# A change to a kernel

A Trainium2 kernel in raw Bass. Each change is traced through the code before it is run; then its result is given, and at the end why.

## The inputs

From the reference program:

~~~python
D_MODEL = 1024
BATCH = 1
SEQ = 2048
DEPTH = 1
DEC_BATCH = 8
DEC_SEQ = 4
PAST_LEN = 1024
PAGE_SIZE = 128
HEAD_DIM = 64
HEADS_PER_GROUP = 4
WINDOWS = (128, 512, 2048)
DILATIONS = (1, 4, 16)
N_HEADS = HEADS_PER_GROUP * len(WINDOWS)
ATTN_W = N_HEADS * HEAD_DIM
ATTN_OUT_W = HEADS_PER_GROUP * HEAD_DIM
BLOCK = 128
POOL_WINDOWS = (2, 4, 8, 16)
POOL_GROUPS = len(POOL_WINDOWS)
POOL_GW = 128
POOL_W = POOL_GROUPS * POOL_GW
POOL_STATE = max(POOL_WINDOWS) - 1
N_EXPERT_GROUPS = 4
EXPERTS_PER_GROUP = 8
N_EXPERTS = N_EXPERT_GROUPS * EXPERTS_PER_GROUP
TOP_K = 2
D_EXPERT = 512
MOE_BLOCK = 128
IN_W = 3 * ATTN_W + POOL_W + 2 * D_MODEL
NEG = -1e30
EPS = 1e-6
kernel_name = "hybrid_dilated_pool_hmoe_step"
_drawn_inputs = setup_inputs
def setup_inputs(seed: int = 0) -> dict:
    key = jax.random.key(seed)
    ks = iter(jax.random.split(key, 32))
    def nrm(shape, scale=1.0):
        return jax.random.normal(next(ks), shape, jnp.float32) * scale
    inp = {}
    inp['x_prompt'] = nrm((BATCH, SEQ, D_MODEL))
    inp['x_sample'] = nrm((DEC_BATCH, DEC_SEQ, D_MODEL))
    for w in WINDOWS:
        lb = min(w, PAST_LEN)
        inp['cache_k_w%d' % w] = nrm((DEC_BATCH, lb, HEADS_PER_GROUP, HEAD_DIM))
        inp['cache_v_w%d' % w] = nrm((DEC_BATCH, lb, HEADS_PER_GROUP, HEAD_DIM))
    inp['state_pool'] = nrm((DEC_BATCH, POOL_STATE, POOL_W))
    inp['ln1'] = 1.0 + nrm((D_MODEL,), 0.02)
    inp['w_in'] = nrm((D_MODEL, IN_W), D_MODEL ** -0.5)
    inp['q_gain'] = 1.0 + nrm((N_HEADS, HEAD_DIM), 0.02)
    inp['k_gain'] = 1.0 + nrm((N_HEADS, HEAD_DIM), 0.02)
    inp['pool_lin'] = nrm((POOL_GROUPS, POOL_GW, POOL_GW), POOL_GW ** -0.5)
    inp['pool_scale'] = 1.0 + nrm((POOL_W,), 0.02)
    inp['w_pa'] = nrm((ATTN_OUT_W, D_MODEL), ATTN_OUT_W ** -0.5)
    inp['w_pb'] = nrm((POOL_W, D_MODEL), POOL_W ** -0.5)
    inp['w_o'] = nrm((D_MODEL, D_MODEL), D_MODEL ** -0.5)
    inp['ln2'] = 1.0 + nrm((D_MODEL,), 0.02)
    inp['w_rg'] = nrm((D_MODEL, N_EXPERT_GROUPS), D_MODEL ** -0.5)
    inp['b_rg'] = nrm((N_EXPERT_GROUPS,), 0.01)
    inp['w_re'] = nrm((D_MODEL, N_EXPERTS), D_MODEL ** -0.5)
    inp['b_re'] = nrm((N_EXPERTS,), 0.01)
    inp['w_gate'] = nrm((N_EXPERTS, D_MODEL, D_EXPERT), D_MODEL ** -0.5)
    inp['w_up'] = nrm((N_EXPERTS, D_MODEL, D_EXPERT), D_MODEL ** -0.5)
    inp['w_down'] = nrm((N_EXPERTS, D_EXPERT, D_MODEL), D_EXPERT ** -0.5)
    return inp
def setup_inputs(seed=0):
    import zlib
    import numpy as np
    out = dict(_drawn_inputs(seed))
    spreads = {}
    factors = {'q_gain': 6.253,
     'k_gain': 2.842,
     'pool_scale': 3.072,
     'b_rg': 17.379,
     'ln2': 3.197,
     'b_re': 8.0}
    for name, (base, spread) in spreads.items():
        noise = np.random.default_rng([zlib.crc32(name.encode()), seed]).standard_normal(out[name].shape)
        drawn = base * np.exp(spread * noise) if base else spread * noise
        out[name] = __import__('jax').numpy.asarray(drawn.astype(out[name].dtype))
    for name, factor in factors.items():
        out[name] = (out[name] * factor).astype(out[name].dtype)
    return out
~~~

## The kernel

This version passes the check below. Parts that the changes do not touch are left out, as marked.

~~~python
from contextlib import ExitStack
import concourse.bass as bass
from concourse import mybir
F32 = mybir.dt.float32
F32R = mybir.dt.float32r
I32 = mybir.dt.int32
U32 = mybir.dt.uint32
ACT = mybir.ActivationFunctionType
ALU = mybir.AluOpType
AX = mybir.AxisListType
P = 128
D = 1024
KC = D // P
SEQ, DEC_B, DEC_S = 2048, 8, 4
NS = DEC_B * DEC_S
TILES = SEQ // P + 1
ROWS = TILES * P
HD, HG = 64, 4
GW = HG * HD
NG = 3
AW = NG * GW
# ... lines 22 to 37 left out
def by_twos(eng, n, body, peeled=1):
    for t in range(2 * peeled):
        body(t, t % 2, t // 2)
    if n // 2 > peeled:
        with eng.Fori(peeled, n // 2) as j:
# ... lines 43 to 46 left out
def rows(t):
    return bass.ds(t * P, P)
def wait_apart(eng, sem, count, done):
    if not isinstance(count, int) or count > 0:
        eng.wait_ge(*done)
        eng.wait_ge(sem, count)
# ... lines 53 to 59 left out
    def sem(self, name):
        self.sems.append(self.ctx.enter_context(self.nc.semaphore(f"{self.stage}_{name}")))
        return self.sems[-1]
# ... lines 63 to 70 left out
def norm_and_turn(nc, x, ln1, ident_in, xT):
    with ExitStack() as ctx:
# ... lines 73 to 87 left out
        squared = m.sem("squared")
        rooted = m.sem("rooted")
        inverted = m.sem("inverted")
        normed = m.sem("normed")
        turns = m.sem("turns")
        hi_done = m.sem("hi_done")
        lo_done = m.sem("lo_done")
        stored = [m.pool_sem(f"stored{s}") for s in range(2)]
        block = m.block()
        @block.sync
        def _(sp):
            sp.dma_start(lnrow[:, :], ln1[None, :].partition_broadcast(P)).then_inc(consts_in, 16)
            sp.dma_start(ident[:, :], ident_in).then_inc(consts_in, 16)
            def load(t, s, k):
                if not (isinstance(t, int) and t < 2):
                    sp.wait_ge(normed, t - 1)
                sp.dma_start(xin[:, s, :], x[rows(t), :]).then_inc(x_in[s], 16)
            by_twos(sp, TILES, load)
        @block.gpsimd
        def _(pool):
            pool.memset(eps[:, :], EPS).then_inc(eps_set, 1)
            def store(t, s, k):
                pool.wait_ge(lo_done, t + 1)
                pool.dma_start(xT[t].rearrange("p a c n -> p a (c n)"), split[:, s, :, :].bitcast(F32)).then_inc(stored[s], 16)
            by_twos(pool, TILES, store)
            pool.wait_ge(stored[0], 16 * (TILES - TILES // 2))
            pool.wait_ge(stored[1], 16 * (TILES // 2))
        @block.scalar
        def _(act):
            act.wait_ge(eps_set, 1)
            def root(t, s, k):
                act.wait_ge(x_in[s], 16 * k + 16)
                if not (isinstance(t, int) and t < 2):
                    act.wait_ge(normed, t - 1)
                act.activation(junk[:, :], xin[:, s, :], ACT.Square, accum_out=ss[:, s:s + 1]).then_inc(squared, 1)
                act.wait_ge(squared, t + 1)
                act.activation(rms[:, s:s + 1], ss[:, s:s + 1], ACT.Sqrt, bias=eps[:, 0:1],
                               scale=1.0 / D).then_inc(rooted, 1)
            def step(t, s, k):
                if not (isinstance(t, int) and t == TILES - 1):
                    root(t + 1, 1 - s, k + s)
                act.wait_ge(turns, t + 1)
                if not (isinstance(t, int) and t < 2):
                    act.wait_ge(stored[s], 16 * k)
                act.activation(split[:, s, 0, :].rearrange("p (b n) -> p b n", b=2), turned[:, s, :, :],
                               ACT.Copy).then_inc(hi_done, 1)
            root(0, 0, 0)
            by_twos(act, TILES, step)
        @block.vector
        def _(dve):
            dve.wait_ge(consts_in, 32)
            def norm(t, s):
                dve.wait_ge(rooted, t + 1)
                dve.reciprocal(rstd[:, s:s + 1], rms[:, s:s + 1]).then_inc(inverted, 1)
                dve.wait_ge(inverted, t + 1)
                if not (isinstance(t, int) and t < 2):
                    dve.wait_ge(turns, t - 1)
                dve.scalar_tensor_tensor(xn[:, s, :], xin[:, s, :], rstd[:, s:s + 1], lnrow[:, :],
                                         ALU.mult, ALU.mult).then_inc(normed, 1)
            def step(t, s, k):
                if not (isinstance(t, int) and t == TILES - 1):
                    norm(t + 1, 1 - s)
                dve.wait_ge(hi_done, t + 1)
                dve.tensor_tensor(split[:, s, 1, :].rearrange("p (b n) -> p b n", b=2), turned[:, s, :, :],
                                  split[:, s, 0, :].bitcast(F32).rearrange("p (b n) -> p b n", b=2),
                                  ALU.subtract).then_inc(lo_done, 1)
            norm(0, 0)
            by_twos(dve, TILES, step)
        @block.tensor
        def _(pe):
            pe.wait_ge(consts_in, 32)
            def step(t, s, k):
                pe.wait_ge(normed, t + 1)
                if not (isinstance(t, int) and t < 2):
                    pe.wait_ge(lo_done, t - 1)
                for c in range(KC):
                    last = pe.transpose(turned[:, s, c // 4, (c % 4) * P:(c % 4 + 1) * P],
                                        xn[:, s, c * P:(c + 1) * P], ident[:, :])
                last.then_inc(turns, 1)
            by_twos(pe, TILES, step)
# ... lines 168 to 174 stand in the diff
        w_raw = m.sb("w_raw", [P, KC, D])
        w_hi = [m.sb(f"w_hi{i}", [P, KC, D], F32R) for i in range(2)]
        w_lo = [m.sb(f"w_lo{i}", [P, KC, D], F32R) for i in range(2)]
        xs = m.sb("xs", [P, 2, 2, KC, P], F32R)
        out = m.sb("out", [P, 2, D])
        sq = m.sb("sq", [P, AW])
        gain = m.sb("gain", [P, 2, AW])
        eps = m.sb("eps", [P, 1])
        ss = m.sb("ss", [P, heads])
        rms = m.sb("rms", [P, heads])
        rstd = m.sb("rstd", [P, heads])
        acc = m.ps("acc", [P, 2, 2, 512])
        consts_in = m.sem("consts_in")
        eps_set = m.sem("eps_set")
        w_first = [m.pool_sem(f"w_first{c}") for c in range(KC)]
        w_loaded = m.pool_sem("w_loaded")
        w_hi_done = m.sem("w_hi_done")
        w_lo_done = m.sem("w_lo_done")
        x_loaded = [m.sem(f"x_loaded{s}") for s in range(2)]
        copied = m.sem("copied")
        products = m.sem("products")
        squared = m.sem("squared")
        summed = m.sem("summed")
        rooted = m.sem("rooted")
# ... lines 199 to 221 stand in the diff
                by_twos(sp, TILES, load)
            sp.wait_ge(copied, 16 * (TILES - 1) * len(groups))
        @block.gpsimd
        def _(pool):
            pool.memset(eps[:, :], EPS).then_inc(eps_set, 1)
            def load_w(g):
                _, col, nb = groups[g]
                for c in range(KC):
                    if g:
                        pool.wait_ge(w_lo_done, KC * (g - 1) + c + 1)
                    pool.dma_start(w_raw[:, c, 0:2 * nb], w_in[c * P:(c + 1) * P, col:col + 2 * nb]).then_inc(w_loaded if g else w_first[c], 16)
            load_w(0)
            for g in range(len(groups)):
# ... lines 235 to 248 stand in the diff
                w, cs = width(g), bass.ds(c, 1)
                act.activation(w_hi[g % 2][:, cs, 0:w], w_raw[:, cs, 0:w], ACT.Copy).then_inc(w_hi_done, 1)
            act.wait_ge(eps_set, 1)
            for c in range(KC):
                act.wait_ge(w_first[c], 16)
                split_w(0, c)
# ... lines 255 to 270 stand in the diff
                by_twos(act, TILES, tile)
        @block.vector
        def _(dve):
            def split_w(g, c):
                w, cs = width(g), bass.ds(c, 1)
                dve.wait_ge(w_hi_done, c + (KC * g + 1))
                dve.tensor_tensor(w_lo[g % 2][:, cs, 0:w], w_raw[:, cs, 0:w], w_hi[g % 2][:, cs, 0:w].bitcast(F32),
                                  ALU.subtract).then_inc(w_lo_done, 1)
            dve.wait_ge(consts_in, 32)
            for c in range(KC):
                split_w(0, c)
# ... lines 282 to 300 stand in the diff
                    by_twos(dve, TILES, tile)
                elif g + 1 < len(groups):
                    for c in range(KC):
                        split_w(g + 1, c)
        @block.tensor
        def _(pe):
            for g, (name, _, nb) in enumerate(groups):
                hi, lo = w_hi[g % 2], w_lo[g % 2]
# ... lines 309 to 323 stand in the diff
def wait(eng, sem, count):
    if not isinstance(count, int) or count > 0:
        eng.wait_ge(sem, count)
def by_fours(eng, n, body, peel_last=False):
    for s in range(4):
        body(s, s, 0)
    with eng.Fori(1, n // 4 - peel_last) as j:
        for s in range(4):
            body(j * 4 + s, s, j)
    if peel_last:
        for s in range(4):
            body(n - 4 + s, s, n // 4 - 1)
def prompt_attention(nc, z, att, ident_in, bias_in):
    NB = SEQ // P
    steps = NB * NG
    with ExitStack() as ctx:
        m = Memory(nc, ctx, "attn")
        ident = m.sb("ident", [P, P])
        bias = m.sb("bias", [P, NG + 1, HG, 2 * P])
        bias1 = m.sb("bias1", [P, HG, 2 * P])
        q = m.sb("q", [P, 4, GW])
        k = m.sb("k", [P, 4, 2, GW])
        v = m.sb("v", [P, 4, 2, GW])
        qkT = m.sb("qkT", [P, 2, 6, P])
        sc = m.sb("sc", [P, 2, HG, 2 * P])
        pr = m.sb("pr", [P, 2, HG, 2 * P])
        prT = m.sb("prT", [P, 2, HG, 2, P])
        nmax = m.sb("nmax", [P, 4, HG])
        out = m.sb("out", [P, 4, HG, HD + 2])
        ps_turn = m.ps("turn", [P, 2, 512])
        ps_sc = m.ps("sc_ps", [P, HG, 2 * P])
        ps_prT = m.ps("prT_ps", [P, HG, 2, P])
        ps_o = m.ps("o_ps", [P, 2, 512])
        consts_in = m.sem("consts_in")
        qk_in = [m.sem(f"qk_in{s}") for s in range(4)]
        v_in = [m.sem(f"v_in{s}") for s in range(4)]
        qk_turned = m.sem("qk_turned")
        qk_copied = m.sem("qk_copied")
        scored = m.sem("scored")
        biased = m.sem("biased")
        maxed = m.sem("maxed")
        negated = m.sem("negated")
        exped = m.sem("exped")
        p_turned = m.sem("p_turned")
        p_copied_act = m.sem("p_copied_act")
        p_copied_dve = m.sem("p_copied_dve")
        weighted = m.sem("weighted")
        o_copied = m.sem("o_copied")
        stored = [m.pool_sem(f"stored{s}") for s in range(4)]
        block = m.block()
        def nk(g):
            return 1 if g == 2 else 2
        def view(name, g):
            a = z[name][:, g * GW:(g + 1) * GW]
            return a.rearrange("(l r) c -> r l c", r=DIL[g])
        def place(g, i):
            if DIL[g] == NB:
                return i, 0, 0
            if g == 0:
                return 0, i * P, (max(i - 1, 0) * P if isinstance(i, int) else (i - 1) * P)
            if isinstance(i, int):
                return i % DIL[g], i // DIL[g] * P, max(i // DIL[g] - 1, 0) * P
            return i[1], i[0] * P, (i[0] - 1) * P
        def all_blocks(eng, body):
            for g in range(NG):
                def one(t, s, j, g=g):
                    i = t if isinstance(t, int) or g != 1 else (j, s)
                    body(g, g * NB + t, s, g * (NB // 4) + j, i)
                by_fours(eng, NB, one, peel_last=(g == NG - 1))
        @block.sync
        def _(sp):
            sp.dma_start(ident[:, :], ident_in).then_inc(consts_in, 16)
            sp.dma_start(bias[:, :, :, :], bias_in[0:NG + 1].rearrange("g p h k -> p g h k")).then_inc(consts_in, 16)
            sp.dma_start(bias1[:, :, :], bias_in[NG + 1]).then_inc(consts_in, 16)
            def load(g, n, s, j, i):
                r, own, former = place(g, i)
                wait(sp, qk_turned, n - 3)
                wait_apart(sp, weighted, n - 3, (consts_in, 48))
                qv, kv, vv = view("q", g), view("k", g), view("v", g)
                sp.dma_start(q[:, s, :], qv[r, bass.ds(own, P), :]).then_inc(qk_in[s], 16)
# ... lines 404 to 409 left out
        def _(pool):
            def store(g, n, s, j, i):
# ... lines 412 to 414 left out
                pool.dma_start(dst[r, bass.ds(own, P), :], out[:, s, :, :].rearrange("p h e -> p (h e)")).then_inc(stored[s], 16)
            all_blocks(pool, store)
            for s in range(4):
                pool.wait_ge(stored[s], 16 * steps // 4)
        @block.tensor
        def _(pe):
# ... lines 421 to 456 left out
            def step(g, n, s, j, i):
                first = isinstance(i, int) and i < 2
                gb = g - 1 if first else g
                sb_, jb = (s + 2) % 4, (j if s >= 2 else j - 1)
                if not (isinstance(n, int) and n < 2):
                    turn_p(gb, n - 2, sb_)
                scores(g, n, s)
                sn, jn = (s + 1) % 4, (j if s < 3 else j + 1)
                if not (isinstance(n, int) and n == steps - 1):
                    turn_qk(g, n + 1, sn, jn)
                if not (isinstance(n, int) and n < 2):
                    weigh_v(gb, n - 2, sb_, jb)
# ... lines 469 to 473 left out
        def _(dve):
# ... lines 475 to 483 left out
            def step(g, n, s, j, i):
                gb = g - 1 if isinstance(i, int) and i < 2 else g
                if not (isinstance(n, int) and n < 2):
                    copy_p(gb, n - 2, (s + 2) % 4)
                b = 2 - nk(g)
                table = bias[:, g, :, b * P:2 * P]
                if g == 0 and isinstance(i, int) and i == 0:
                    table = bias[:, NG, :, :]
                if g == 1 and isinstance(i, int) and i < DIL[1]:
# ... lines 493 to 495 left out
                dve.scalar_tensor_tensor(sc[:, s % 2, :, b * P:2 * P], ps_sc[:, :, b * P:2 * P], HD ** -0.5,
                                         table, ALU.mult, ALU.add).then_inc(biased, 1)
                dve.wait_ge(biased, n + 1)
                wait(dve, stored[s], 16 * j)
# ... lines 500 to 502 left out
                dve.tensor_scalar(nmax[:, s, :], out[:, s, :, HD], -1.0, None, ALU.mult).then_inc(negated, 1)
                if not (isinstance(n, int) and n < 2):
# ... lines 505 to 510 left out
        def _(act):
            def copy_p(g, n, s):
# ... lines 513 to 515 left out
                act.activation(prT[:, s % 2, 0:2, b:2, :], ps_prT[:, 0:2, b:2, :], ACT.Copy).then_inc(p_copied_act, 1)
            def copy_qk(n, s):
                act.wait_ge(qk_turned, n + 1)
                wait(act, scored, n - 1)
                act.activation(qkT[:, s % 2, :, :].rearrange("p (a x) n -> p a (x n)", a=2), ps_turn[:, :, 0:3 * P],
                               ACT.Copy).then_inc(qk_copied, 1)
            copy_qk(0, 0)
            def step(g, n, s, j, i):
                gb = g - 1 if isinstance(i, int) and i < 2 else g
                if not (isinstance(n, int) and n < 2):
                    copy_p(gb, n - 2, (s + 2) % 4)
                if not (isinstance(n, int) and n == steps - 1):
# ... lines 528 to 536 left out
def sample_and_pooling(nc, z, att, caches_kv, joined, sbias_in, state, pool_lin, pool_scale, ident_in, inv_count_in, poolT):
# ... lines 538 to 541 left out
    with ExitStack() as ctx:
# ... lines 543 to 602 left out
        def _(sp):
# ... lines 604 to 609 left out
            def load(t, s, j):
                wait(sp, turned, t - 3)
                sp.dma_start(u[:, s, :], z["u"][rows(t), :]).then_inc(u_in[s], 16)
# ... lines 613 to 673 left out
        def _(act):
# ... lines 675 to 679 left out
            def copy(t, s, k):
                act.wait_ge(turned, t + 1)
                act.activation(uT[:, :, bass.ds(t * P + PAD, P)], ps_turn[:, s, :, :], ACT.Copy).then_inc(copied, 1)
# ... lines 683 to 688 left out
            for g in range(PG):
                last = act.activation(ext[:, g, :, PSTATE:EXT], ps_turn[:, 0, g, 0:NS].rearrange("p (b s) -> p b s", b=DEC_B), ACT.Copy)
            last.then_inc(copied, 1)
            act.wait_ge(turned, TILES + 1)
            for g in range(PG):
                last = act.activation(ext[:, g, :, 0:PSTATE], ps_turn[:, 1, g, 0:DEC_B * PSTATE].rearrange("p (b t) -> p b t", b=DEC_B), ACT.Copy)
# ... lines 695 to 697 left out
            def next_hi():
                nonlocal n_jobs
                for n in range(n_jobs, min(n_jobs + 2, len(jobs))):
# ... lines 701 to 705 left out
                    act.activation(res_hi[:, n % 2, 0:b - a], ps_lin[:, n % 2, 0:b - a], ACT.Copy, scale=scale[:, g:g + 1]).then_inc(hi_done, 1)
# ... lines 707 to 720 left out
        def _(dve):
            n_jobs = 0
            def next_lo():
                nonlocal n_jobs
                for n in range(n_jobs, min(n_jobs + 2, len(jobs))):
# ... lines 726 to 729 left out
                    dve.scalar_tensor_tensor(res_lo[:, n % 2, 0:b - a], ps_lin[:, n % 2, 0:b - a], scale[:, g:g + 1],
                                             res_hi[:, n % 2, 0:b - a].bitcast(F32), ALU.mult, ALU.subtract).then_inc(lo_done, 1)
                n_jobs = min(n_jobs + 2, len(jobs))
            def products(o):
# ... lines 734 to 736 left out
            def scores(o):
                g, n, pr = products(o)
                dve.wait_ge(k_in, seen[g])
                dve.tensor_tensor(pr, keys[:, 0:n, :], q[:, g, :][:, None, :].broadcast_to([P, n, HD]), ALU.mult).then_inc(k_read, 1)
# ... lines 741 to 744 left out
                dve.scalar_tensor_tensor(sc[:, 0:n], sc[:, 0:n], HD ** -0.5, sbias[:, g, 0:n], ALU.mult, ALU.add).then_inc(steps, 1)
# ... lines 746 to 748 left out
                dve.tensor_scalar(nmax[:, :], att_out[:, g, HD:HD + 1], -1.0, None, ALU.mult).then_inc(negated, 1)
            def weigh(o):
                g, n, pr = products(o)
                dve.wait_ge(v_in, seen[g])
                dve.wait_ge(exped, o + 1)
                dve.tensor_tensor(pr, values[:, 0:n, :], ex[:, 0:n, None].broadcast_to([P, n, HD]), ALU.mult).then_inc(v_read, 1)
# ... lines 755 to 769 left out
            def means(g):
# ... lines 771 to 782 left out
                own_step(dve.tensor_tensor(head[:, g, :], src[:, PAD:2 * PAD], inv[:, g, :], ALU.mult))
                own_step(dve.scalar_tensor_tensor(zT[:, g, 0:SEQ], src[:, PAD:W], 1.0 / w, uT[:, g, PAD:W], ALU.mult, ALU.subtract))
                own_step(dve.scalar_tensor_tensor(zT[:, g, SEQ:SEQ + NS].rearrange("p (b s) -> p b s", b=DEC_B), esrc[:, :, PSTATE:EXT], 1.0 / w,
                                                  ext[:, g, :, PSTATE:EXT], ALU.mult, ALU.subtract))
# ... lines 787 to 798 left out
def merge_and_route(nc, x, z, att, poolT, w_pa, w_pb, w_o, ln2, w_rg, b_rg, w_re, b_re, ident_in, h_out, xn_out, logits_out):
    NL = EG + NE
    with ExitStack() as ctx:
# ... lines 802 to 841 left out
        x_loaded = [m.sem(f"x_loaded{s}") for s in range(2)]
# ... lines 843 to 863 left out
        normed = m.sem("normed")
# ... lines 865 to 872 left out
        def there(t):
            return not isinstance(t, int) or 0 <= t < TILES
        w_rows = [(w_pa, c) for c in range(KA)] + [(w_pb, c) for c in range(KP)] + [(w_o, c) for c in range(KC)]
        @block.sync
        def _(sp):
# ... lines 878 to 886 left out
            def load(t, s, k):
                wait_apart(sp, a_mixed, t - 1, (consts_in, 96))
                sp.dma_start(a_in[:, s].rearrange("p g h e -> p g (h e)"), att[:, rows(t), :].rearrange("g p e -> p g e")).then_inc(a_loaded[s], 16)
# ... lines 890 to 892 left out
                sp.dma_start(gates[:, 0, :], z["ga"][rows(t), :]).then_inc(g_loaded, 16)
                sp.dma_start(gates[:, 1, :], z["gb"][rows(t), :]).then_inc(g_loaded, 16)
                wait_apart(sp, normed, t - 1, (consts_in, 96))
                if not (isinstance(t, int) and t < 2):
                    wait_apart(sp, h_stored[s], 16 * k, (consts_in, 96))
                sp.dma_start(xh[:, s, :], x[rows(t), :]).then_inc(x_loaded[s], 16)
            by_twos(sp, TILES, load)
        @block.gpsimd
        def _(pool):
            pool.memset(eps[:, :], EPS).then_inc(eps_set, 1)
            def store(t, s, k):
                wait_apart(pool, h_done, t + 1, (eps_set, 1))
                pool.dma_start(h_out[rows(t), :], xh[:, s, :]).then_inc(h_stored[s], 16)
                wait_apart(pool, normed, t + 1, (eps_set, 1))
                pool.dma_start(xn_out[rows(t), :], xn[:, :]).then_inc(n_stored, 16)
                wait_apart(pool, l_done, t + 1, (eps_set, 1))
                pool.dma_start(logits_out[rows(t), :], logits[:, s, :]).then_inc(l_stored, 16)
# ... lines 910 to 915 left out
        def _(pe):
# ... lines 917 to 931 left out
            def step(t, s, k):
# ... lines 933 to 951 left out
                if there(t - 2):
                    pe.wait_ge(normed, t - 1)
# ... lines 954 to 965 left out
        def _(act):
            act.wait_ge(eps_set, 1)
            for i in range(KW):
                act.wait_ge(w_in_sem[i % 2], 16 * (i // 2 + 1))
                act.activation(w_hi[:, i, :], w_raw[:, i % 2, :], ACT.Copy).then_inc(w_hi_done, 1)
# ... lines 971 to 980 left out
            def step(t, s, k):
                if there(t - 1):
                    act.wait_ge(m_turned, t)
                    wait(act, o_product, t - 1)
                    act.activation(mT[:, 0, :, :].rearrange("p (b c) n -> p b (c n)", b=2), ps_turn[:, :, :], ACT.Copy).then_inc(m_hi, 1)
                if there(t):
                    act.wait_ge(a_turned, t + 1)
                    wait(act, a_product, t)
                    act.activation(aT[:, 0, :, :].rearrange("p c n -> p (c n)"), ps_turn[:, 0, 0:GW], ACT.Copy).then_inc(a_hi, 1)
                if there(t) and there(t + 1):
                    weigh(t + 1)
                if there(t - 2):
                    act.wait_ge(n_turned, t - 1)
                    wait(act, l_product, t - 2)
                    act.activation(xnT[:, :, :].rearrange("p (b c) n -> p b (c n)", b=2), ps_turn[:, :, :], ACT.Copy).then_inc(n_copied, 1)
# ... lines 996 to 1001 left out
        def _(dve):
# ... lines 1003 to 1006 left out
            def combine(t, s, k):
# ... lines 1008 to 1014 left out
                dve.tensor_tensor(a[:, :, :, HD + 1], a[:, :, :, HD + 1], wt[:, :, :], ALU.mult).then_inc(own, 1)
# ... lines 1016 to 1020 left out
                dve.tensor_tensor(wt[:, :, :], wt[:, :, :], den[:, None, :].broadcast_to([P, NG, HG]), ALU.mult).then_inc(own, 1)
                dve.wait_ge(own, 5 * t + 4)
                for g in range(NG):
                    last = dve.tensor_tensor(a[:, g, :, 0:HD], a[:, g, :, 0:HD], wt[:, g, :, None].broadcast_to([P, HG, HD]), ALU.mult)
# ... lines 1025 to 1036 left out
            def step(t, s, k):
# ... lines 1038 to 1041 left out
                if there(t):
                    dve.wait_ge(g_loaded, 32 * (t + 1))
                    dve.wait_ge(p_product, t + 1)
                    dve.tensor_tensor(halves(gates[:, 1, :]), halves(gates[:, 1, :]), ps_p[:, :, :], ALU.mult).then_inc(gated, 1)
# ... lines 1046 to 1048 left out
                if there(t):
                    dve.wait_ge(a_product, t + 1)
                    dve.tensor_tensor(halves(gates[:, 0, :]), halves(gates[:, 0, :]), ps_a[:, :, :], ALU.mult).then_inc(gated, 1)
# ... lines 1052 to 1054 left out
                if there(t - 1):
                    dve.wait_ge(o_product, t)
                    dve.wait_ge(x_loaded[1 - s], 16 * (k + s))
# ... lines 1058 to 1062 left out
                if there(t - 1):
# ... lines 1064 to 1068 left out
                    dve.scalar_tensor_tensor(xn[:, :], xh[:, 1 - s, :], rstd[:, 0:1], lnrow[:, :], ALU.mult, ALU.mult).then_inc(normed, 1)
# ... lines 1070 to 1072 left out
def routing(nc, logits_in, a, slots, weight_out, counts_out, over_out, pairs):
    PADT, PADE = 16, 16
    with ExitStack() as ctx:
# ... lines 1076 to 1078 left out
        before = m.sb("before", [P, P])
# ... lines 1080 to 1122 left out
        stored = m.sem("stored")
        block = m.block()
        @block.sync
        def _(sp):
            for dst, src in ((lg[:, :, :], logits_in.rearrange("(t p) n -> p t n", p=P)), (ones[:, :], a["ones"]),
                             (before[:, :], a["before"]), (real[:, :], a["real"]), (first_g[:, :], a["first_group"]),
# ... lines 1129 to 1131 left out
            sp.dma_start(weight_out.rearrange("(t p) k -> p t k", p=P), weight[:, :, :], allow_slow_non_contiguous=True).then_inc(stored, 16)
            sp.dma_start(over_out, owner_i[0:1, :]).then_inc(stored, 16)
            sp.dma_start(counts_out, total_i[0:1, :, :].rearrange("p a e -> p (a e)")).then_inc(stored, 16)
            sp.wait_ge(stored, 48)
# ... lines 1136 to 1162 left out
        def _(pe):
            pe.wait_ge(loaded, 144)
            pe.wait_ge(chosen, 1)
            for i, (a0, b0) in enumerate(((0, HALF), (HALF, TILES))):
# ... lines 1167 to 1169 left out
                last = pe.matmul(ps_rank[:, i, 0:w], before[:, :], flat, start=True, stop=True)
            last.then_inc(counted, 1)
        @block.vector
        def _(dve):
# ... lines 1174 to 1183 left out
            def pick_first(out, values, best, order, n, scratch):
                then(dve.tensor_tensor(out, values, over(best, n), ALU.is_equal))
                then(dve.tensor_tensor(out, out, table(order, n), ALU.mult))
# ... lines 1187 to 1194 left out
            then(dve.tensor_scalar(g4[2][:, :, :], g4[0][:, :, :], 1.0, 1e30, ALU.subtract, ALU.mult))
            for g in range(EG):
                here = slice(g * EPG, (g + 1) * EPG)
                then(dve.tensor_tensor(el[:, :, here], lg[:, :, EG + g * EPG:EG + (g + 1) * EPG], over(g4[0][:, :, g], EPG), ALU.mult))
# ... lines 1199 to 1201 left out
            then(dve.scalar_tensor_tensor(tmp[:, :, :], e1[:, :, :], -3e38, el[:, :, :], ALU.mult, ALU.add))
# ... lines 1203 to 1205 left out
            then(dve.tensor_tensor(e1[:, :, :], e1[:, :, :], over(real[:, :], NE), ALU.mult))
            then(dve.tensor_tensor(e2[:, :, :], e2[:, :, :], over(real[:, :], NE), ALU.mult))
# ... lines 1208 to 1210 left out
            then(dve.scalar_tensor_tensor(t1[6][:, :], t1[5][:, :], 1.0, t1[4][:, :], ALU.add, ALU.mult))
            then(dve.reciprocal(weight[:, :, 0], t1[6][:, :]))
            then(dve.tensor_tensor(weight[:, :, 1], weight[:, :, 0], t1[5][:, :], ALU.mult))
# ... lines 1214 to 1247 left out
            then(dve.tensor_scalar(start[:, :], start[:, :], float(P), float((NE - 1) * 2 * P), ALU.mult, ALU.add))
            then(dve.tensor_tensor(start[:, :], start[:, :], base[:, :], ALU.subtract))
            then(dve.tensor_tensor(beyond[:, :, :], beyond[:, :, :], table(start[:, :], NE), ALU.mult))
            then(dve.tensor_tensor(where[:, :, :], where[:, :, :], beyond[:, :, :], ALU.add))
            for k, e in enumerate((e1, e2)):
                then(dve.tensor_tensor(tmp[:, :, :], where[:, :, :], e[:, :, :], ALU.mult))
# ... lines 1254 to 1261 left out
def experts(nc, xn, slots, counts_in, w_gate, w_up, w_down, ident_in, y_tok):
    U = 12
    with ExitStack() as ctx:
# ... lines 1265 to 1287 left out
        class Kind:
            def __init__(self, f, number):
                self.number = number
                self.xg = m.sb(f"xg_{f}", [P, D])
                self.xT = m.sb(f"xT_{f}", [P, 2, KC, P], F32R)
# ... lines 1293 to 1308 left out
                self.stored = m.pool_sem(f"stored_{f}")
# ... lines 1310 to 1312 left out
        def loop(eng, body):
            body(0, 0, 0)
            body(1, 1, 0)
            with eng.Fori(1, NE // 2 - 1) as j:
# ... lines 1317 to 1320 left out
        def x_blocks(eng, e):
            return eng.value_load(counts[0:1, bass.ds(e + NE, 1)], min_val=1, max_val=NE)
        def is_last(e):
            return isinstance(e, int) and e == NE - 1
        def if_x(eng, e, do, otherwise):
            count = eng.value_load(counts[0:1, bass.ds(e, 1)], min_val=0, max_val=SEQ + NS)
            with eng.If(count > P):
                do()
            with eng.Else():
                otherwise()
        def x_then_m(eng, run_x, skip_x, run_m):
            def one(e, s, k):
                if_x(eng, e, lambda: run_x(e), lambda: skip_x(e))
                run_m(e)
            loop(eng, one)
# ... lines 1336 to 1352 left out
        def _(pool):
# ... lines 1354 to 1363 left out
            def scatter(B, e, s):
                pool.wait_ge(B.y_copied, e + 1)
                pool.sem_inc(passed, 1)
                pool.indirect_dma_start(out=y_tok, out_offset=bass.IndirectOffsetOnAxis(ap=rows_out[:, s, B.number:B.number + 1], axis=0),
                                        in_=B.y[:, :], in_offset=None).then_inc(B.stored, 16)
            def step(e, s, k):
# ... lines 1370 to 1380 left out
                wait(pool, M.stored, 16 * e)
                pick(rows_out, e, s, 1, e * 2 + 3 - is_last(e))
                pool.sem_inc(passed, 1)
                with pool.If(this_has_x):
                    scatter(X, e, s)
                    pool.wait_ge(X.stored, 16 * x_blocks(pool, e))
# ... lines 1387 to 1395 left out
            pool.wait_ge(M.stored, 16 * NE)
# ... lines 1397 to 1404 left out
        def _(pe):
# ... lines 1406 to 1411 left out
            def gate_up(B, e, i):
                half = i // 4
                wait(pe, w_lo, U * e + i + 1)
                for c in (2 * (i % 4), 2 * (i % 4) + 1):
                    for n, (part, w) in enumerate(((0, gu_hi), (0, gu_lo), (1, gu_hi))):
                        last = pe.matmul(ps_gu[:, half, :, :].rearrange("p a n -> p (a n)"), B.xT[:, part, c, :],
# ... lines 1418 to 1470 left out
        def _(act):
            def split_hi(e, i):
# ... lines 1473 to 1475 left out
                act.activation(hi, raw, ACT.Copy).then_inc(w_hi, 1)
            def x_hi(B, e):
                act.wait_ge(B.x_turned, e + 1)
                wait(act, B.used, U * (e - 1) + 8)
                act.activation(B.xT[:, 0].rearrange("p (b c) n -> p b (c n)", b=2), ps_turn[:, :, :], ACT.Copy).then_inc(B.x_hi, 1)
            def sigmoid(B, e, half):
                act.wait_ge(B.used, U * e + 4 * half + 4)
                wait(act, B.hidden, 2 * e - 1 + half)
                act.activation(B.sig[:, half, :], ps_gu[:, half, 0, :], ACT.Sigmoid).then_inc(B.sigged, 1)
            def h_hi(B, e, half):
                act.wait_ge(B.h_turned, 2 * e + half + 1)
                wait(act, B.used, U * e)
                act.activation(B.hT[:, 0, 2 * half:2 * half + 2, :].rearrange("p c n -> p (c n)"), ps_h[:, half, 0:2 * P],
                               ACT.Copy).then_inc(B.h_hi, 1)
            def store_y(B, e):
# ... lines 1491 to 1493 left out
                else:
                    wait(act, M.stored, 16 * e)
                act.activation(B.y[:, :].rearrange("p (b n) -> p b n", b=2), ps_y[:, :, :], ACT.Copy).then_inc(B.y_copied, 1)
# ... lines 1497 to 1538 left out
        def _(dve):
# ... lines 1540 to 1543 left out
            def x_lo(B, e):
                dve.wait_ge(B.x_hi, e + 1)
                dve.tensor_tensor(B.xT[:, 1].rearrange("p (b c) n -> p b (c n)", b=2), ps_turn[:, :, :],
                                  B.xT[:, 0].bitcast(F32).rearrange("p (b c) n -> p b (c n)", b=2), ALU.subtract).then_inc(B.x_lo, 1)
            def hidden(B, e, half):
                dve.wait_ge(B.sigged, 2 * e + half + 1)
                wait(dve, B.h_turned, 2 * e - 1 + half)
                dve.tensor_tensor(B.hid[:, half, :], B.sig[:, half, :], ps_gu[:, half, 0, :], ALU.mult).then_inc(B.gated, 1)
                dve.wait_ge(B.gated, 2 * e + half + 1)
                dve.tensor_tensor(B.hid[:, half, :], B.hid[:, half, :], ps_gu[:, half, 1, :], ALU.mult).then_inc(B.hidden, 1)
# ... lines 1554 to 1597 left out
def expert_overflow(nc, xn, slots, over_in, w_gate, w_up, w_down, ident_in, y_tok):
    with ExitStack() as ctx:
# ... lines 1600 to 1630 left out
        stored = m.pool_sem("stored")
        block = m.block()
        def each(eng, body):
            eng.wait_ge(consts_in, 32)
            n = eng.value_load(over[0:1, 0:1], min_val=0, max_val=OVER)
            with eng.If(n > 0):
                with eng.Fori(0, OVER) as j:
                    body(j)
            with eng.Else():
                eng.wait_ge(consts_in, 32)
# ... lines 1641 to 1651 left out
        def _(pool):
# ... lines 1653 to 1656 left out
            with pool.If(n > 0):
                with pool.Fori(0, OVER // 2) as k:
                    for half in range(2):
# ... lines 1660 to 1666 left out
                        pool.indirect_dma_start(out=y_tok, out_offset=bass.IndirectOffsetOnAxis(ap=idx[:, half, 1:2], axis=0),
                                                in_=y[:, :], in_offset=None).then_inc(stored, 16)
                        pool.wait_ge(stored, 16 * j + 16)
# ... lines 1670 to 1696 left out
        def _(act):
            act.sem_inc(fresh, 1)
            def step(j):
                act.wait_ge(x_turned, j + 1)
                act.activation(xgT[:, :, :].rearrange("p (b c) n -> p b (c n)", b=2), ps_turn[:, :, :], ACT.Copy).then_inc(x_copied, 1)
                act.wait_ge(gu_done, j + 1)
                act.activation(hid[:, 0, :], ps_gu[:, 0, :], ACT.Sigmoid).then_inc(sigged, 1)
                act.wait_ge(h_turned, j + 1)
                act.activation(hidT[:, :, :].rearrange("p c n -> p (c n)"), ps_turn[:, 0, :], ACT.Copy).then_inc(h_copied, 1)
                act.wait_ge(y_done, j + 1)
                act.activation(y[:, :].rearrange("p (b n) -> p b n", b=2), ps_y[:, :, :], ACT.Copy).then_inc(y_copied, 1)
                act.wait_ge(stored, 16 * j + 16)
# ... lines 1709 to 1711 left out
        def _(dve):
            def step(j):
                dve.wait_ge(sigged, j + 1)
                dve.tensor_tensor(hid[:, 1, :], hid[:, 0, :], ps_gu[:, 0, :], ALU.mult).then_inc(gated, 1)
                dve.wait_ge(gated, j + 1)
                dve.tensor_tensor(hid[:, 1, :], hid[:, 1, :], ps_gu[:, 1, :], ALU.mult).then_inc(hidden, 1)
            each(dve, step)
def add_results(nc, h, y_tok, weight_in, y_prompt, y_sample):
    with ExitStack() as ctx:
        m = Memory(nc, ctx, "final")
        SLOTS = 3
# ... lines 1723 to 1730 left out
        stored = [m.sem(f"stored{s}") for s in range(SLOTS)]
# ... lines 1732 to 1745 left out
        def _(dve):
            dve.wait_ge(loaded, 16)
            for t in range(TILES):
                s, n = t % SLOTS, n_rows(t)
                dve.wait_ge(tile_in[s], 48 * (t // SLOTS + 1))
                wait(dve, stored[s], 16 * (t // SLOTS))
                dve.scalar_tensor_tensor(out[0:n, s, :], ys[0:n, s, 0, :], weight[0:n, t, 0:1], ht[0:n, s, :], ALU.mult, ALU.add).then_inc(one, 1)
                dve.wait_ge(one, t + 1)
                dve.scalar_tensor_tensor(out[0:n, s, :], ys[0:n, s, 1, :], weight[0:n, t, 1:2], out[0:n, s, :], ALU.mult, ALU.add).then_inc(two, 1)
        @block.scalar
        def _(act):
            for t in range(TILES):
                s = t % SLOTS
                act.wait_ge(two, t + 1)
                if t < TILES - 1:
                    act.dma_start(y_prompt[t * P:(t + 1) * P, :], out[:, s, :]).then_inc(stored[s], 16)
                else:
                    act.dma_start(y_sample, out[0:NS, s, :]).then_inc(stored[s], 16)
            for s in range(SLOTS):
                act.wait_ge(stored[s], 16 * ((TILES + SLOTS - 1 - s) // SLOTS))
# ... lines 1766 to 1787 left out
def build(nc, a, outs):
    def dram(name, shape, dt=F32):
        return nc.dram_tensor(name, shape, dt).ap()
    xT = dram("xT", [TILES, P, 2, KC, P])
    z = {n: dram("z_" + n, [ROWS, w]) for n, w in (("q", AW), ("k", AW), ("v", AW), ("u", PW), ("ga", D), ("gb", D))}
# ... lines 1793 to 1804 left out
    norm_and_turn(nc, a["x"], a["ln1"], a["ident"], xT)
    project(nc, xT, a["w_in"], a["q_gain"], a["k_gain"], z, kept_rows(a, outs))
# ... lines 1807 to 1815 left out
def constants(np):
# ... lines 1817 to 1839 left out
    return {
        "ident": np.eye(P, dtype=np.float32),
        "ones": np.ones((P, P), np.float32),
        "before": (np.arange(P)[:, None] < np.arange(P)[None, :]).astype(np.float32),
# ... lines 1844 to 1880 left out
~~~

## The check

Each version is built for the chip and then run in the instruction-level simulator with its race detector on. The run must end, and the outputs must be finite and agree with the reference within bounds. A version can fail by a data race, a semaphore race, a deadlock, NaN or inf, wrong values, a read of memory that it has not written, or a refusal by the build. The simulator fills memory that was never written with NaN and refuses most reads of bytes that still belong to an earlier tile. The race detector takes semaphore waits and drains, with what follows from them, as order. Queue order serves between TensorE's matmuls and transposes, except in the row-tile case below; on another engine it does not order a compute instruction's write after an earlier compute instruction's read, whatever the distance. It also counts as data races, when nothing orders them, two engines on one PSUM bank and 32-partition quadrant, reads included; two matmuls from different row tiles of one tiling mode into one bank and quadrant; and two Pool instructions in which different Q7 cores both read or both write the same 16 partitions, the cores being counted from each operand's start partition. A wait on an engine's compute instruction covers its earlier compute instructions. Most reads of SBUF or PSUM bytes last written under another tensor's name are refused, padding included.

## Change 1, to the kernel above

~~~diff
--- before.py
+++ after.py
@@ -168,7 +168,6 @@
 def project(nc, xT, w_in, q_gain, k_gain, z, kept):
     groups = [("q", 0, 384), ("k", AW, 384), ("v", 2 * AW, 384), ("u", 3 * AW, 256),
               ("ga", 3 * AW + PW, 512), ("gb", 3 * AW + PW + D, 512)]
-    n_slot = (TILES - TILES // 2, TILES // 2)
     heads = AW // HD
     with ExitStack() as ctx:
         m = Memory(nc, ctx, "proj")
@@ -199,23 +198,28 @@
         inverted = m.sem("inverted")
         scaled = m.sem("scaled")
         left_psum = m.sem("left_psum")
-        ready = m.sem("ready")
+        normed = m.sem("normed")
+        copied_out = m.sem("copied_out")
         stored = [m.pool_sem(f"stored{s}") for s in range(2)]
         block = m.block()
         def width(g):
             return 2 * groups[g][2]
+        def seat(g, s, k):
+            return (g * TILES + s) % 2, k + (g * TILES + s) // 2
+        def wait_output(eng, g, t):
+            if g < 2:
+                wait(eng, normed, t + (g * TILES + 1))
+            else:
+                wait(eng, copied_out, t + ((g - 2) * TILES + 1))
         @block.sync
         def _(sp):
             sp.dma_start(gain[:, 0, :], q_gain.rearrange("h d -> (h d)")[None, :].partition_broadcast(P)).then_inc(consts_in, 16)
             sp.dma_start(gain[:, 1, :], k_gain.rearrange("h d -> (h d)")[None, :].partition_broadcast(P)).then_inc(consts_in, 16)
             for g in range(len(groups)):
                 def load(t, s, k, g=g):
-                    before = g * TILES + t
-                    if not (isinstance(t, int) and t < 2):
-                        sp.wait_ge(products, before - 1)
-                    elif g and t < 2:
-                        sp.wait_ge(products, g * TILES)
-                    sp.dma_start(xs[:, s, :, :, :].bitcast(F32), xT[t]).then_inc(x_loaded[s], 16)
+                    q, _ = seat(g, s, k)
+                    wait(sp, products, t + (g * TILES - 1))
+                    sp.dma_start(xs[:, q, :, :, :].bitcast(F32), xT[t]).then_inc(x_loaded[q], 16)
                     if not (isinstance(t, int) and t == TILES - 1):
                         dst, src = kept[g]
                         sp.dma_start(dst[bass.ds(k, 1), s], src[bass.ds(k, 1), s]).then_inc(copied, 16)
@@ -235,14 +239,14 @@
                 if g + 1 < len(groups):
                     load_w(g + 1)
                 def store(t, s, k, g=g):
-                    pool.wait_ge(ready, g * TILES + t + 1)
-                    pool.dma_start(z[groups[g][0]][rows(t), :], out[:, s, 0:width(g)]).then_inc(stored[s], 16)
+                    q, _ = seat(g, s, k)
+                    wait_output(pool, g, t)
+                    pool.dma_start(z[groups[g][0]][rows(t), :], out[:, q, 0:width(g)]).then_inc(stored[q], 16)
                 by_twos(pool, TILES, store)
             for s in range(2):
-                pool.wait_ge(stored[s], 16 * n_slot[s] * len(groups))
-        def slot_free(eng, g, t, s, k):
-            if not (isinstance(t, int) and t < 2 and g == 0):
-                eng.wait_ge(stored[s], 16 * (g * n_slot[s] + k))
+                pool.wait_ge(stored[s], 16 * ((TILES * len(groups) + 1 - s) // 2))
+        def slot_free(eng, q, before):
+            wait(eng, stored[q], 16 * before)
         @block.scalar
         def _(act):
             def split_w(g, c):
@@ -255,16 +259,17 @@
             for g, (name, _, nb) in enumerate(groups):
                 def tile(t, s, k, g=g, name=name, nb=nb):
                     n = g * TILES + t
+                    q, before = seat(g, s, k)
                     act.wait_ge(products, n + 1)
                     if name in "qk":
-                        act.activation(sq[:, :].rearrange("p (b n) -> p b n", b=2), acc[:, s, :, 0:nb],
+                        act.activation(sq[:, :].rearrange("p (b n) -> p b n", b=2), acc[:, q, :, 0:nb],
                                        ACT.Square).then_inc(squared, 1)
                         act.wait_ge(summed, n + 1)
                         act.activation(rms[:, :], ss[:, :], ACT.Sqrt, bias=eps[:, 0:1], scale=1.0 / HD).then_inc(rooted, 1)
                     else:
-                        slot_free(act, g, t, s, k)
-                        act.activation(out[:, s, 0:2 * nb].rearrange("p (b n) -> p b n", b=2), acc[:, s, :, 0:nb],
-                                       ACT.Sigmoid if name in ("ga", "gb") else ACT.Copy).then_inc(ready, 1)
+                        slot_free(act, q, before)
+                        act.activation(out[:, q, 0:2 * nb].rearrange("p (b n) -> p b n", b=2), acc[:, q, :, 0:nb],
+                                       ACT.Sigmoid if name in ("ga", "gb") else ACT.Copy).then_inc(copied_out, 1)
                     if s == 1 and g + 1 < len(groups):
                         act.wait_ge(w_loaded, 16 * KC * (g + 1))
                         split_w(g + 1, k)
@@ -282,19 +287,20 @@
             for g, (name, _, nb) in enumerate(groups):
                 def tile(t, s, k, g=g, nb=nb):
                     n = g * TILES + t
+                    q, before = seat(g, s, k)
                     dve.wait_ge(squared, n + 1)
                     dve.tensor_reduce(ss[:, :], sq[:, :].rearrange("p (h d) -> p h d", d=HD), AX.X, ALU.add).then_inc(summed, 1)
                     dve.wait_ge(rooted, n + 1)
                     dve.reciprocal(rstd[:, :], rms[:, :]).then_inc(inverted, 1)
                     dve.wait_ge(inverted, n + 1)
-                    slot_free(dve, g, t, s, k)
+                    slot_free(dve, q, before)
                     for b in range(2):
                         r = rstd[:, b * 6:(b + 1) * 6][:, :, None].broadcast_to([P, 6, HD])
-                        last = dve.tensor_tensor(out[:, s, b * nb:(b + 1) * nb].rearrange("p (h d) -> p h d", d=HD),
-                                                 acc[:, s, b, 0:nb].rearrange("p (h d) -> p h d", d=HD), r, ALU.mult)
+                        last = dve.tensor_tensor(out[:, q, b * nb:(b + 1) * nb].rearrange("p (h d) -> p h d", d=HD),
+                                                 acc[:, q, b, 0:nb].rearrange("p (h d) -> p h d", d=HD), r, ALU.mult)
                     last.then_inc(scaled, 1)
                     dve.wait_ge(scaled, n + 1)
-                    dve.tensor_tensor(out[:, s, 0:AW], out[:, s, 0:AW], gain[:, g, :], ALU.mult).then_inc(ready, 1)
+                    dve.tensor_tensor(out[:, q, 0:AW], out[:, q, 0:AW], gain[:, g, :], ALU.mult).then_inc(normed, 1)
                     if s == 1:
                         split_w(g + 1, k)
                 if name in "qk":
@@ -309,15 +315,16 @@
                 pe.wait_ge(w_lo_done, KC * (g + 1))
                 def tile(t, s, k, g=g, nb=nb, hi=hi, lo=lo):
                     n = g * TILES + t
-                    pe.wait_ge(x_loaded[s], 16 * (g * n_slot[s] + k) + 16)
+                    q, before = seat(g, s, k)
+                    pe.wait_ge(x_loaded[q], 16 * before + 16)
                     if not (isinstance(t, int) and t < 2):
-                        pe.wait_ge(ready, n - 1)
+                        wait_output(pe, g, t - 2)
                     elif g:
-                        pe.wait_ge(ready, g * TILES)
+                        wait_output(pe, g - 1, TILES + t - 2)
                     for c in range(KC):
                         for i, (xp, w) in enumerate(((0, hi), (0, lo), (1, hi))):
                             for b in range(2):
-                                last = pe.matmul(acc[:, s, b, 0:nb], xs[:, s, xp, c, :], w[:, c, b * nb:(b + 1) * nb],
+                                last = pe.matmul(acc[:, q, b, 0:nb], xs[:, q, xp, c, :], w[:, c, b * nb:(b + 1) * nb],
                                                  start=(c == 0 and i == 0), stop=(c == KC - 1 and i == 2))
                     last.then_inc(products, 1)
                 by_twos(pe, TILES, tile)
~~~

### Trace

**Step 1. The hunks in order.**
- `n_slot` goes.
- Semaphore `ready` becomes `normed` and `copied_out`. Helpers `seat` and `wait_output` appear.
- SP load: the `xs` slot and `x_loaded` index become `q`, and the `products` wait is rewritten.
- Pool store: the `out` slot and `stored` index become `q`. The final wait and `slot_free` are rewritten.
- ACT tile: reads `acc[:, q]`, writes `out[:, q]`, increments `copied_out`.
- DVE tile: the same slot change, increments `normed`.
- PE tile: `xs`, `acc`, the `x_loaded` count and the output wait change.

**Step 2. Does `seat` give the true global parity and use count?** TILES = 2048/128 + 1 = 17, with six groups, so n = 17g + t runs 0 to 101. With t = 2k + s, `(g * TILES + s) % 2` is n % 2, and `k + (g * TILES + s) // 2` is n // 2.
- g=0, t=0: (0, 0). t=1: (1, 0).
- g=1, t=0: n=17 gives (1, 8). The earlier odd tiles are 1,3,...,15, eight of them.
- g=1, t=1: n=18 gives (0, 9). The earlier even tiles are 0,...,16, nine of them.
- g=2, t=0: n=34 gives (0, 17).
- g=5, t=16: k=8, s=0, n=101 gives (1, 50).

In the loop k is the register value j and s is a Python integer, so `q` stays static and `before` is j plus a constant. The tail of `by_twos` is left out. The SP load body, which tests for `t == TILES - 1`, shows that it receives that tile, and its s=0, k=8 follow from the parity convention.

**Step 3. SP load against the previous reader of `xs`.** The line is `wait(sp, products, t + (g * TILES - 1))`, a count of n − 1.
- n=0 and n=1 give −1 and 0, integers that `wait` skips. Both slots are fresh.
- n=2 waits for 1, so tile 0 is finished in slot 0.
- n=17, slot 1, waits for 16. Tile 15, the last user of slot 1, is the sixteenth product.
- n=18, slot 0, waits for 17, which covers tile 16.

The old code waited for 17 at n=17 because both groups began at slot 0. The looser wait fits the new parity. `products` is incremented on the last matmul, and the Trainium skill says matmuls complete in program order, so all 48 matmuls of the tile have read `xs`.

**Step 4. Can two loads in flight fill one `x_loaded` count early?** Load n+2 waits `products` ≥ n+1, and the PE reaches that only after `pe.wait_ge(x_loaded[q], 16 * before + 16)` for tile n. One load per semaphore is therefore in flight. At n=17 the PE waits for 16·8+16 = 144 on `x_loaded[1]`, the ninth odd load. The numbers agree. The `kept` copy still uses `s` and `k`, which index the cache copy and not a slot; 16 copies per group match `copied` at 16·16·6.

**Step 5. Output counts.** `name in "qk"` is true for g=0 and 1, so DVE increments `normed` 34 times. ACT increments `copied_out` for g=2 to 5, 68 times. `wait_output` asks `normed` for n+1 when g<2, and `copied_out` for (g−2)·17+t+1 otherwise. First store: `normed` ≥ 1. g=1, t=16: 34. g=2, t=0: `copied_out` ≥ 1. g=5, t=16: 16+51+1 = 68. Each semaphore has a single incrementing engine in queue order, so no wait can be met by a different engine's increment.

**Step 6. PE writes to `acc` after its readers.** `acc` is [P,2,2,512] in fp32, so each (q, b) fills one 2 KiB bank. PE tile n must follow the reader of n−2.
- t ≥ 2: `wait_output(pe, g, t - 2)` names n−2 in the same group.
- g=1, t=0: `wait_output(pe, 0, 15)` waits `normed` ≥ 16, covering tile 15 of slot 1. t=1: 17, covering tile 16.
- g=2, t=0: `normed` ≥ 15+17+1 = 33, tile 32. t=1: 34, tile 33.
- g=2, t=2: `copied_out` ≥ 1, tile 34.
- g=3, t=0, n=51: `copied_out` ≥ 16, tile 49.

ACT's Square also reads the bank in g<2. It precedes `normed` through `squared`, the reduce, `summed`, `rooted` and the scaling, so a wait on `normed` covers it.

**Step 7. Can ACT and DVE sit on one bank together?** Within a tile, DVE's scaling waits `rooted`, after the Square. ACT may move on to Square of n+1, in the other parity's banks. It cannot reach n+2 before PE tile n+2, which waits for tile n's `normed`. At the border DVE may read `acc[:, 1]` for n=33 while ACT reads `acc[:, 0]` for n=34: different banks. ACT at n=35 needs PE tile 35, which waits `normed` ≥ 34. This holds where the old common slot 0 no longer does.

**Step 8. Reuse of `out`.** DVE and ACT call `slot_free`, which waits `stored[q]` ≥ 16·(n//2). At n=34, `stored[0]` ≥ 272, the seventeen stores of tiles 0 to 32. Across the change of writer, DVE's write of tile 32 reaches ACT through `normed`, the store and `stored`. Store n is issued only after its output exists, which follows `slot_free`, so one store per semaphore is in flight. n=0 and 1 give `before` 0 and are skipped. The final wait: (102+1)//2 = 51 and 102//2 = 51, and there are 51 even and 51 odd tiles. That agrees.

**Step 9. Do the weight splits suffer?** `if s == 1` and `split_w(g + 1, k)` keep local s and k: t=1,3,...,15 give k=0..7, all eight chunks. ACT overwrites `w_hi[(g + 1) % 2]` only after `products` ≥ 17g+2, past group g−1's last matmul. DVE's `w_lo` follows through `w_hi_done`. Had `q` been used here, odd groups would have split nine times; it is not.

**Step 10. Could the looser loads or Pool's order deadlock?** Pool issues all stores of g−1, then `load_w(g + 1)` waits for splits of group g, done during g−1 by ACT and DVE. Those need stores already ahead in the queue. Tile 17g on ACT or DVE needs the store of 17g−2, also ahead. SP looks back two tiles, PE two tiles and to weights split in the previous group. No cycle closes.

**Step 11. Small shared buffers and names.** `sq` of n+1 follows `summed` ≥ n+1. `rms` of n+1 follows `summed` ≥ n+2, behind DVE's `inverted` wait. `rstd` is rewritten after `scaled`. All are untouched. `n_slot` and `ready` have no remaining use in the printed body of `project`. `wait` is a module function, present when `project` is called. The stage prefix keeps `proj_normed` apart from the first stage's `normed`. One more semaphore is small beside the 256 on the core, of which some are reserved; how the class recycles them is left out. New operands change only a static slot index, so shapes and engines stay legal.

**Step 12. Weighing.** No fault was found. The riskiest access is PE's first write of `acc[:, 0]` in group 2, where the reader's semaphore changes. It is closed by `wait_output(pe, g - 1, TILES + t - 2)`, which asks `normed` for 33. What remains uncertain is the left-out helper code. The forecast is that this version passes.

Verdict before the run: it passes the check (chance of passing: 93 in 100).

### Result

The version passed the check.

## Why change 1 passed

A near version failed with a semaphore race:

~~~text
SemaphoreRace: Activation (I-1125) increments semaphore 136:proj_ready from 34 to 35 and is not ordered after Pool (I-815)'s wait for it >= 34, which can be met by DVE (I-1479) (incremented it to 34) and also by this update: on hardware the wait may pass after either.
~~~

From that version to this one:

~~~diff
--- before.py
+++ after.py
@@ -199,5 +199,6 @@
         scaled = m.sem("scaled")
         left_psum = m.sem("left_psum")
-        ready = m.sem("ready")
+        normed = m.sem("normed")
+        copied_out = m.sem("copied_out")
         stored = [m.pool_sem(f"stored{s}") for s in range(2)]
         block = m.block()
@@ -206,4 +207,9 @@
         def seat(g, s, k):
             return (g * TILES + s) % 2, k + (g * TILES + s) // 2
+        def wait_output(eng, g, t):
+            if g < 2:
+                wait(eng, normed, t + (g * TILES + 1))
+            else:
+                wait(eng, copied_out, t + ((g - 2) * TILES + 1))
         @block.sync
         def _(sp):
@@ -235,9 +241,9 @@
                 def store(t, s, k, g=g):
                     q, _ = seat(g, s, k)
-                    pool.wait_ge(ready, g * TILES + t + 1)
+                    wait_output(pool, g, t)
                     pool.dma_start(z[groups[g][0]][rows(t), :], out[:, q, 0:width(g)]).then_inc(stored[q], 16)
                 by_twos(pool, TILES, store)
             for s in range(2):
-                pool.wait_ge(stored[s], 16 * (TILES * len(groups) + 1 - s) // 2)
+                pool.wait_ge(stored[s], 16 * ((TILES * len(groups) + 1 - s) // 2))
         def slot_free(eng, q, before):
             wait(eng, stored[q], 16 * before)
@@ -264,5 +270,5 @@
                         slot_free(act, q, before)
                         act.activation(out[:, q, 0:2 * nb].rearrange("p (b n) -> p b n", b=2), acc[:, q, :, 0:nb],
-                                       ACT.Sigmoid if name in ("ga", "gb") else ACT.Copy).then_inc(ready, 1)
+                                       ACT.Sigmoid if name in ("ga", "gb") else ACT.Copy).then_inc(copied_out, 1)
                     if s == 1 and g + 1 < len(groups):
                         act.wait_ge(w_loaded, 16 * KC * (g + 1))
@@ -295,5 +301,5 @@
                     last.then_inc(scaled, 1)
                     dve.wait_ge(scaled, n + 1)
-                    dve.tensor_tensor(out[:, q, 0:AW], out[:, q, 0:AW], gain[:, g, :], ALU.mult).then_inc(ready, 1)
+                    dve.tensor_tensor(out[:, q, 0:AW], out[:, q, 0:AW], gain[:, g, :], ALU.mult).then_inc(normed, 1)
                     if s == 1:
                         split_w(g + 1, k)
@@ -312,5 +318,8 @@
                     q, before = seat(g, s, k)
                     pe.wait_ge(x_loaded[q], 16 * before + 16)
-                    wait(pe, ready, n - 1)
+                    if not (isinstance(t, int) and t < 2):
+                        wait_output(pe, g, t - 2)
+                    elif g:
+                        wait_output(pe, g - 1, TILES + t - 2)
                     for c in range(KC):
                         for i, (xp, w) in enumerate(((0, hi), (0, lo), (1, hi))):
~~~

The weakest place is the border from group 1 to group 2, where the output's writer changes from DVE to Activation. With slots alternating over the whole run, tile 34 takes slot 0, so Activation's `slot_free` waits only `stored[0]` ≥ 272, which covers tile 32. Nothing there waits for tile 33's output or its store, so Pool may still be at its wait for tile 33 when Activation finishes tile 34.

In the near version both engines incremented `ready`. DVE brings it to 34 for tile 33 and Activation brings it to 35, ordered neither after Pool's wait for ≥ 34 nor after DVE's increment to 34; the message names these instructions. The rule behind the message, for increments of 1 as here: an increment that a wait did not count must be ordered after the wait or after the increments that the wait counted.

Here `normed` is incremented by DVE only and `copied_out` by Activation only. `wait_output(pool, 1, 16)` asks `normed` for 34, which no Activation update can meet.

The original kernel shared `ready` safely: at tile 34 its wait was `stored[0]` ≥ 16 · (2 · 9) = 288, the eighteenth slot-0 store, which is tile 33's.

The near version's final wait for slot 0 also came to 16 · 103 // 2 = 824, while 51 stores give 816. It would likely hang (not run); the added parentheses make it 816.

On a chip. No chip run of this version is shown, and a pass in the simulator leaves that open.

The trace in hindsight. The forecast was right. Step 5 decided it: each output semaphore has "a single incrementing engine", which is what the near version lacked. It did not say why a shared count breaks under the new seats, namely that Activation's tile 34 waits for tile 32's store and not for tile 33's output or store. Step 12 named the PE write to `acc[:, 0]` as riskiest, where the near run failed at Pool's wait instead. Step 8's recount of 51 and 51 covers the near version's other fault. Step 2 rested on the left-out tail of `by_twos`, and step 11 left the class's handling of semaphores open; the pass removes both doubts for this build in the simulator.

To carry over. When a buffer-slot numbering changes, recheck each semaphore that two engines increment in turn: the slot wait that ordered the second engine's first increment after the last wait on the first engine's increments may now cover an earlier tile, and that increment, where each adds 1, is then safe only if something else orders it after that wait or it is ordered after the increments that the wait counted.
